# A change to a kernel

A Trainium2 kernel in Tile. Each change is traced through the code before it is run; then its result is given, and at the end why.

## The inputs

From the reference program:

~~~python
D_MODEL = 1024
BATCH = 1
SEQ = 1024
DEPTH = 1
D_RNN = D_MODEL
RG_HEADS = 4
RG_BLOCK = D_RNN // RG_HEADS
RG_C = 8.0
CONV4_WIDTH = 4
D_CONV = D_MODEL
CONV3_WIDTH = 3
D_FF = ((8 * D_MODEL + 3 * 256 - 1) // (3 * 256)) * 256
PLE_DIM = 256
EPS = 1e-6
IN_SPLITS = (D_RNN, D_RNN, D_CONV, D_CONV, D_CONV, D_MODEL, D_MODEL)
W_IN = sum(IN_SPLITS)
IN_OFFSETS = tuple(int(v) for v in np.cumsum(IN_SPLITS)[:-1])
kernel_name = "hybrid_rglru_shortconv_block"
_drawn_inputs = setup_inputs
def setup_inputs(seed: int = 0) -> dict:
    key = jax.random.key(seed)
    ks = jax.random.split(key, 20)
    def nrm(k, shape, fan_in):
        return jax.random.normal(k, shape, jnp.float32) * (fan_in ** -0.5)
    def gain(k, shape):
        return 1.0 + 0.05 * jax.random.normal(k, shape, jnp.float32)
    def bias(k, shape):
        return 0.02 * jax.random.normal(k, shape, jnp.float32)
    x = jax.random.normal(ks[0], (BATCH, SEQ, D_MODEL), jnp.float32)
    p = jax.random.normal(ks[1], (DEPTH, BATCH, SEQ, PLE_DIM), jnp.float32)
    g_mix = gain(ks[2], (DEPTH, D_MODEL))
    w_in = nrm(ks[3], (DEPTH, D_MODEL, W_IN), D_MODEL)
    conv4_w = nrm(ks[4], (DEPTH, CONV4_WIDTH, D_RNN), CONV4_WIDTH)
    conv4_b = bias(ks[5], (DEPTH, D_RNN))
    w_rg_r = nrm(ks[6], (DEPTH, RG_HEADS, RG_BLOCK, RG_BLOCK), RG_BLOCK)
    b_rg_r = bias(ks[7], (DEPTH, RG_HEADS, RG_BLOCK))
    w_rg_i = nrm(ks[8], (DEPTH, RG_HEADS, RG_BLOCK, RG_BLOCK), RG_BLOCK)
    b_rg_i = bias(ks[9], (DEPTH, RG_HEADS, RG_BLOCK))
    a_c = jax.random.uniform(ks[10], (DEPTH, D_RNN), jnp.float32, minval=0.9, maxval=0.999)
    a0 = a_c ** (1.0 / RG_C)
    lru_lambda = jnp.log(a0) - jnp.log1p(-a0)
    conv3_w = nrm(ks[11], (DEPTH, CONV3_WIDTH, D_CONV), CONV3_WIDTH)
    w_out = nrm(ks[12], (DEPTH, D_MODEL, D_MODEL), D_MODEL)
    g_ffn = gain(ks[13], (DEPTH, D_MODEL))
    w_gate_up = nrm(ks[14], (DEPTH, D_MODEL, 2 * D_FF), D_MODEL)
    w_down = nrm(ks[15], (DEPTH, D_FF, D_MODEL), D_FF)
    g_ple = gain(ks[16], (DEPTH, D_MODEL))
    w_ple_gate = nrm(ks[17], (DEPTH, D_MODEL, D_MODEL), D_MODEL)
    w_ple = nrm(ks[18], (DEPTH, PLE_DIM, D_MODEL), PLE_DIM)
    g_final = gain(ks[19], (D_MODEL,))
    return {"x": x, "p": p, "g_mix": g_mix, "w_in": w_in, "conv4_w": conv4_w,
            "conv4_b": conv4_b, "w_rg_r": w_rg_r, "b_rg_r": b_rg_r, "w_rg_i": w_rg_i,
            "b_rg_i": b_rg_i, "lru_lambda": lru_lambda, "conv3_w": conv3_w, "w_out": w_out,
            "g_ffn": g_ffn, "w_gate_up": w_gate_up, "w_down": w_down, "g_ple": g_ple,
            "w_ple_gate": w_ple_gate, "w_ple": w_ple, "g_final": g_final}
def setup_inputs(seed=0):
    import zlib
    import numpy as np
    out = dict(_drawn_inputs(seed))
    spreads = {}
    factors = {'b_rg_r': 62.554, 'b_rg_i': 38.711, 'g_ple': 7.587}
    for name, (base, spread) in spreads.items():
        noise = np.random.default_rng([zlib.crc32(name.encode()), seed]).standard_normal(out[name].shape)
        drawn = base * np.exp(spread * noise) if base else spread * noise
        out[name] = __import__('jax').numpy.asarray(drawn.astype(out[name].dtype))
    for name, factor in factors.items():
        out[name] = (out[name] * factor).astype(out[name].dtype)
    return out
~~~

## The kernel

This version passes the check below.

~~~python
from contextlib import ExitStack, nullcontext
import numpy as np
import concourse.bass as bass
import concourse.tile as tile
from concourse import mybir
from concourse.masks import make_identity
from concourse._compat import with_exitstack
F32 = mybir.dt.float32
F32R = mybir.dt.float32r
BF16 = mybir.dt.bfloat16
AF = mybir.ActivationFunctionType
ALU = mybir.AluOpType
P = 128
T = 1024
D = 1024
H = 512
DFF = 2816
NF = DFF // P
EPS = 1e-6
LEAD = 4
C_W4, C_B4, C_BR, C_BI, C_LAM, C_W3, C_GM, C_GF, C_GP, NCST = 0, 32, 40, 48, 56, 64, 88, 96, 104, 112
RX, RY, CB, CC, CX, GR, GC = range(7)
SECTION_ORDER = (RX, CC, CX, CB, GC, GR, RY)
PAIRS = [(h, s) for h in range(4) for s in SECTION_ORDER]
@with_exitstack
def kernel_body(ctx, tc, x, pT, w_in, w_gu, w_rg, w_out, w_down, w_pg, w_ple, cst, g_fin, out):
    nc = tc.nc
    def pool(st, name, bufs):
        return st.enter_context(tc.tile_pool(name=name, bufs=bufs, reuse_waits="tile"))
    cp = ctx.enter_context(tc.tile_pool(name="cp", bufs=1))
    ops = ctx.enter_context(tc.tile_pool(name="ops", bufs=7))
    sm = ctx.enter_context(tc.tile_pool(name="sm", bufs=2))
    ctx.enter_context(tc.tile_pool(name="line", bufs=1)).tile([P, 80], F32, name="line")
    pp = ctx.enter_context(tc.tile_pool(name="pp", bufs=8, space=bass.MemoryType.PSUM))
    m_d = tc.dram_tile([D, T], F32, name="m_d")
    act_d = tc.dram_tile([DFF, T], F32, name="act_d")
    x2_d = tc.dram_tile([T, D], F32, name="x2_d")
    x3_d = tc.dram_tile([T, D], F32, name="x3_d")
    pe_d = tc.dram_tile([T, D], F32, name="pe_d")
    def bank(name):
        return pp.tile([P, H], F32, tag="ps", name=name)
    def sooner(n):
        return tc.high_priority(offset=n) if n else nullcontext()
    ident = cp.tile([P, P], F32, name="ident")
    make_identity(nc, ident)
    cs = cp.tile([P, NCST], F32, name="cs")
    negc = cp.tile([P, 8], F32, name="negc")
    posc = cp.tile([P, 8], F32, name="posc")
    def col(c):
        return cs[:, c:c + 1]
    def split(hi, lo, src):
        nc.scalar.copy(hi, src)
        nc.vector.tensor_sub(lo, src, hi.bitcast(F32))
    def op_of(pieces, name):
        t = ops.tile([P, 2, 4, H], F32R, tag="op", name=name)
        k = 0
        for q in pieces:
            n = q.shape[1]
            split(t[:, 0, k:k + n], t[:, 1, k:k + n], q)
            k += n
        return t
    def each(fn, out, a, b):
        for o, i, j in zip(out, a, b):
            fn(o, i, j)
        return out
    add, sub = nc.vector.tensor_add, nc.vector.tensor_sub
    def halves(t, nk=4):
        return [t[:, 0:2], t[:, 2:nk]]
    def mm(ps, lhs, rhs, first, last, start):
        for n, (i, j) in enumerate(((1, 0), (0, 1), (0, 0))):
            nc.tensor.matmul(ps, lhs(i), rhs(j), start=start and first and n == 0,
                             stop=last and n == 2, skip_group_check=not start)
    def squares(ss, n, piece, jp):
        junk = jp.tile([P, D], BF16, tag="junk", name="junk", bufs=1)
        nc.scalar.activation(junk[:, :piece.shape[1]], piece, AF.Square, accum_out=ss[:, n:n + 1])
    root = [None]
    def rstd(ss, nb):
        v = sm.tile([P, nb], F32, name="rv")
        total = ss[:, 0:nb]
        for n in range(nb, ss.shape[1], nb):
            add(v, total, ss[:, n:n + nb])
            total = v
        nc.vector.tensor_scalar(out=v, in0=total, scalar1=1.0 / D, scalar2=EPS, op0=ALU.mult, op1=ALU.add)
        s = sm.tile([P, nb], F32, name="rs")
        root[0] = nc.scalar.sqrt(s, v)
        y = sm.tile([P, nb], F32, name="ry")
        nc.vector.reciprocal(y, s)
        t = sm.tile([P, nb], F32, name="rt")
        nc.vector.tensor_mul(t, y, y)
        nc.vector.scalar_tensor_tensor(out=t, in0=t, scalar=-0.5, in1=v, op0=ALU.mult, op1=ALU.mult)
        z = sm.tile([P, nb], F32, name="rz")
        nc.vector.scalar_tensor_tensor(out=z, in0=t, scalar=1.5, in1=y, op0=ALU.add, op1=ALU.mult)
        return z
    def scale_rows(xt, y, spread):
        for b in range(4):
            if spread:
                nc.vector.tensor_scalar_mul(xt[b], xt[b], y[:, b:b + 1])
            else:
                nc.scalar.activation(xt[b], xt[b], AF.Copy, scale=y[:, b:b + 1])
    def transposed(xt, kk):
        ps = bank("tp")
        for b in range(4):
            nc.tensor.transpose(ps[:, b * P:(b + 1) * P], xt[b][:, kk * P:(kk + 1) * P], ident)
        return ps
    def norm_half(xt, ss, gc, piece, spread):
        scale_rows(xt, rstd(ss, 4), spread)
        quarters = []
        for kh in range(2):
            q = [piece(), piece()]
            for k in range(4):
                kk = 4 * kh + k
                ps = transposed(xt, kk)
                dst = q[k // 2][:, k % 2]
                if spread and k % 2:
                    nc.vector.tensor_scalar_mul(dst, ps, col(gc + kk))
                else:
                    nc.scalar.activation(dst, ps, AF.Copy, scale=col(gc + kk))
            quarters.append(q)
        return quarters
    def right_operands(r11, r21, xt, ss, gc, piece, held=0):
        o = [op_of(r11, "b11"), op_of(r21, "b21")]
        banks = [bank("X") for _ in range(held)]
        for t in banks:
            nc.vector.memset(t[:, 0:1], 0.0)
        scale_rows(xt, rstd(ss, 4), True)
        second = []
        for kh in range(2):
            q = [piece(), piece()]
            for k in range(4):
                kk = 4 * kh + k
                ps = transposed(xt, kk)
                t = r11[k // 2][:, k % 2]
                nc.vector.scalar_tensor_tensor(out=t, in0=ps, scalar=col(gc + kk), in1=t,
                                               op0=ALU.mult, op1=ALU.subtract)
                nc.scalar.activation(q[k // 2][:, k % 2], ps, AF.Copy, scale=col(gc + kk))
            second.append(q)
            o.append(op_of(r11, "t%d" % (kh + 1)))
        r12, r22 = second
        with tc.high_priority(offset=-160):
            t3 = op_of(each(sub, r12, r22, r12), "t3")
            o.append(op_of(r22, "b22"))
            o.append(t3)
            o.append(op_of(each(sub, r21, r21, r11), "t4"))
        return o, banks
    def stream_pools(st):
        return {n: pool(st, n, bufs) for n, bufs in (("w1", 4), ("w2", 4), ("ws", 2), ("wp", 5), ("ev", 4), ("e0", LEAD), ("wq", 2))}
    def stream(pools, srcs, hops, banks, take, pump=lambda: None, ahead=2, early=0):
        n_pairs = len(srcs)
        order = (1, 2, 6, 5, 7, 3, 4)
        lead = min(LEAD, n_pairs)
        seq = [(q, i) for q in range(lead) for i in (1, 2)]
        slots = []
        for q in range(n_pairs):
            base = 5 * q if q < lead else 5 * (lead - 1) + 7 * (q - lead + 1)
            slots += [(base + 2 * n, q, i) for n, i in enumerate(order) if n > 1 or q >= lead]
        seq += [(q, i) for _, q, i in sorted(slots)]
        parts, dma = {}, [None]
        def part(q, i, j):
            if (q, i, j) not in parts:
                t = pools["w%d" % i].tile([P, 4, P], F32, tag="w", name="part")
                dma[0] = nc.sync.dma_start(out=t, in_=srcs[q][i - 1][:, 4 * (j - 1):4 * j])
                parts[q, i, j] = t
            return parts[q, i, j]
        def source(q, i):
            if i < 3:
                s = part(q, 1, i)
                if q < lead:
                    del parts[q, 1, i]
                return (s,)
            if i == 6:
                a11, a12, a21, a22 = (part(q, *ij) for ij in ((1, 1), (1, 2), (2, 1), (2, 2)))
                s1 = parts[q, 0, 0] = pools["ws"].tile([P, 4, P], F32, tag="ws", name="s1")
                add(s1, a21, a22)
                sub(a21, a11, a21)
                sub(a11, s1, a11)
                sub(a12, a12, a11)
            return (parts.pop((q, *{6: (1, 1), 5: (0, 0), 7: (2, 1), 3: (1, 2), 4: (2, 2)}[i])),)
        def high(s, k):
            t = pools["wq" if k >= 2 * lead and k % 7 > 4 else "wp"].tile([P, 2, 4, P], F32R, tag="wop", name="wop")
            nc.scalar.copy(t[:, 0], s)
            return t, s
        def low(t, s):
            sub(t[:, 1], s, t[:, 0].bitcast(F32))
            return t
        ready = [list(seq), [], [], []]
        def advance(n):
            for j, (fn, by) in reversed(list(enumerate(((source, 2), (high, 1), (low, 0))))):
                k = n + ahead + by
                if 0 <= k < len(seq):
                    with sooner(200 if k < 2 * lead else 0):
                        ready[j + 1].append(fn(*ready[j][k], *((k,) if j == 1 else ())))
        def keep(ps, name):
            t = pools["ev"].tile([P, H], F32, tag="ev", name=name)
            with tc.high_priority(offset=200):
                nc.scalar.copy(t, ps)
            return t
        right = dict(zip((1, 2, 5, 6, 3, 7, 4), hops))
        for n in range(-ahead - 2, 0):
            advance(n)
        X, Y, s1, p5, u2 = {}, {}, {}, {}, {}
        for n, (q, i) in enumerate(seq):
            advance(n)
            w = ready[3][n]
            if i == 1:
                ps = X[q] = banks.pop(0) if banks else bank("X")
            elif i == 2:
                ps = bank("Z")
            elif i == 5:
                ps = Y[q] = bank("Y")
            else:
                ps = (Y if i == 3 else X)[q]
            r = right[i]
            with sooner(150 if n < early else 0):
                for k in range(4):
                    mm(ps, lambda s: w[:, s, k, :], lambda s: r[:, s, k, :], k == 0, k == 3, i in (1, 2, 5))
            if i == 1:
                s1[q] = keep(ps, "s1")
            elif i == 2:
                take(q)(0, 0, ps, s1.pop(q))
            elif i == 5:
                p5[q] = keep(ps, "p5")
            elif i == 6:
                u2[q] = keep(ps, "u2")
            elif i == 3:
                take(q)(0, 1, ps, u2.pop(q))
            elif i == 7:
                take(q)(1, 1, ps, p5.pop(q))
            else:
                take(q)(1, 0, ps, None)
            pump()
        return dma[0].ins
    def deferred(work=()):
        due, count = [], [0]
        def later(n, fn):
            if n:
                due.append((count[0] + n, fn))
            else:
                fn()
        def pump():
            count[0] += 1
            now = [fn for n, fn in due if n <= count[0]]
            due[:] = [(n, fn) for n, fn in due if n > count[0]]
            for fn in now:
                fn()
            if work and next(work[0], False) is False:
                work.pop(0)
        def flush():
            while due or work:
                pump()
        return later, pump, flush
    def outer(a, b, s1, nk, acc, after=lambda i: None, mid=lambda: None):
        def prep(i):
            if i == 1:
                return op_of(a[0, 0], "a11"), op_of(b[0, 0], "b11")
            if i == 2:
                return op_of(a[0, 1], "a12"), op_of(b[1, 0], "b21")
            if i == 5:
                each(add, s1, a[1, 0], a[1, 1])
                each(sub, b[0, 0], b[0, 1], b[0, 0])
                return op_of(s1, "s1"), op_of(b[0, 0], "t1")
            if i == 6:
                each(sub, a[1, 0], a[0, 0], a[1, 0])
                each(sub, a[0, 0], s1, a[0, 0])
                each(sub, b[0, 0], b[1, 1], b[0, 0])
                return op_of(a[0, 0], "s2"), op_of(b[0, 0], "t2")
            if i == 3:
                each(sub, a[0, 1], a[0, 1], a[0, 0])
                return op_of(a[0, 1], "s4"), op_of(b[1, 1], "b22")
            if i == 7:
                each(sub, b[0, 1], b[1, 1], b[0, 1])
                return op_of(a[1, 0], "s3"), op_of(b[0, 1], "t3")
            each(sub, b[1, 0], b[1, 0], b[0, 0])
            return op_of(a[1, 1], "a22"), op_of(b[1, 0], "t4")
        order = (1, 2, 5, 6, 3, 7, 4)
        gives = {1: (0, 0), 2: (0, 0), 5: (1, 1), 6: (0, 1), 3: (0, 1), 7: (1, 1), 4: (1, 0)}
        queue = [prep(1), prep(2)]
        X = [bank("X") for _ in range(4)]
        Y = None
        for n, i in enumerate(order):
            ao, bo = queue.pop(0)
            if 0 < n < 5:
                queue.append(prep(order[n + 2]))
            if i == 2:
                banks = [bank("Z") for _ in range(4)]
            elif i == 5:
                banks = Y = [bank("Y") for _ in range(4)]
            else:
                banks = Y if i == 3 else X
            for tb in range(4):
                for k in range(nk):
                    mm(banks[tb], lambda s: ao[:, s, k, tb * P:(tb + 1) * P], lambda s: bo[:, s, k, :],
                       k == 0, k == nk - 1, i in (1, 2, 5))
                with tc.high_priority(offset=250):
                    acc(gives[i][0] * 4 + tb, gives[i][1], banks[tb])
            after(i)
            if i == 1:
                mid()
                queue.append(prep(5))
    def load(pieces, src, r0, c0, eng=nc.sync):
        for q in pieces:
            n = q.shape[1]
            eng.dma_start(out=q, in_=src[r0:r0 + n * P, c0:c0 + H].rearrange("(k p) t -> p k t", p=P))
            r0 += n * P
    class Frame:
        def __init__(self, st, name, nq):
            self.pq = pool(st, name + "q", nq)
            self.pb = pool(st, name + "b", 4)
            self.pj = pool(st, name + "j", 1)
            self.pa = pool(st, name + "a", 4)
            self.pr = pool(st, name + "r", 4)
        def q(self, name, nk=4):
            return halves(self.pq.tile([P, 4, H], F32, tag="q", name=name), nk)
        def xs(self, name="xt"):
            return [(self.pa if b < 4 else self.pb).tile([P, D], F32, tag="x", name=name) for b in range(8)]
        def r(self):
            return self.pr.tile([P, 2, H], F32, tag="r", name="r")
        def r_late(self):
            return self.pa.tile([P, 2, H], F32, tag="x", name="r_late")
    def x_pieces():
        for half, dh in ((0, 0), (1, 1), (0, 1), (1, 0)):
            for b in range(4 * half, 4 * half + 4):
                yield b, dh
    def load_x(src, xt, part=None):
        for b, dh in x_pieces():
            nc.sync.dma_start(out=xt[b][:, dh * H:(dh + 1) * H], in_=src[b * P:(b + 1) * P, dh * H:(dh + 1) * H])
    def stats():
        return [sm.tile([P, 8], F32, name="ss") for _ in range(2)]
    def residual(xt, ss, fr, last, store):
        def acc(b, dh, ps):
            piece = xt[b][:, dh * H:(dh + 1) * H]
            add(piece, ps, piece)
        def after(i):
            if not last:
                return
            half, dh = {3: (0, 1), 7: (1, 1), 4: (1, 0)}.get(i, (None, None))
            if half is None:
                return
            if i == 3:
                for b in range(4):
                    squares(ss[0], b, xt[b][:, 0:H], fr.pj)
                    nc.sync.dma_start(out=store[b * P:(b + 1) * P, 0:H], in_=xt[b][:, 0:H])
            for b in range(4 * half, 4 * half + 4):
                piece = xt[b][:, dh * H:(dh + 1) * H]
                squares(ss[half], 4 * dh + b % 4, piece, fr.pj)
                nc.sync.dma_start(out=store[b * P:(b + 1) * P, dh * H:(dh + 1) * H], in_=piece)
        return acc, after
    with ExitStack() as st:
        fr = Frame(st, "p0", 5)
        warm = sm.tile([P, 1], F32, name="warm", bufs=1)
        nc.vector.memset(warm, 1.0)
        nc.scalar.sqrt(warm, warm)
        prow, wple = fr.q("prow"), fr.q("wple")
        pl, wl = (ops.tile([P, 2, 4, H], F32R, tag="op", name=n) for n in ("o_p", "o_wple"))
        for h in range(2):
            for k in range(2):
                for t, o, src in ((prow, pl, pT), (wple, wl, w_ple)):
                    nc.sync.dma_start(out=t[h][:, k], in_=src[k * P:(k + 1) * P, h * H:(h + 1) * H])
                    split(o[:, 0, 2 * h + k], o[:, 1, 2 * h + k], t[h][:, k])
        xt = fr.xs()
        for b in range(8):
            nc.sync.dma_start(out=xt[b], in_=x[b * P:(b + 1) * P, :])
            if b == 0:
                nc.sync.dma_start(out=cs, in_=cst)
        ss = stats()
        def ple(dh, tbs=range(8)):
            for tb in tbs:
                ps = bank("ple")
                c = (tb % 4) * P
                for k in range(2):
                    mm(ps, lambda s: pl[:, s, 2 * (tb // 4) + k, c:c + P], lambda s: wl[:, s, 2 * dh + k, :],
                       k == 0, k == 1, True)
                t = fr.pj.tile([P, H], F32, tag="peo", name="peo", bufs=2)
                (nc.vector.tensor_copy if dh == 0 and tb < 4 else nc.scalar.copy)(t, ps)
                nc.sync.dma_start(out=pe_d[tb * P:(tb + 1) * P, dh * H:(dh + 1) * H], in_=t)
        ple(0)
        ple(1, range(4))
        for b in range(4):
            squares(ss[0], b, xt[b], fr.pj)
        r11, r21 = norm_half(xt[0:4], ss[0][:, 0:4], C_GM, fr.r, True)
        ple(1, range(4, 8))
        for b in range(4):
            squares(ss[1], b, xt[4 + b], fr.pj)
        hops, banks = right_operands(r11, r21, xt[4:8], ss[1][:, 0:4], C_GM, fr.r_late)
    with ExitStack() as st:
        sp = stream_pools(st)
        wp = sp["wp"]
        zp = pool(st, "zp", 7)
        tp = pool(st, "tp", 6)
        store = {}
        def ztile(name, early=False):
            return (sp["e0"].tile([P, 544], F32, tag="z", name=name)[:, 0:H + 4] if early
                    else zp.tile([P, H + 4], F32, tag="z", name=name))
        def ttile(name):
            return tp.tile([P, H], F32, tag="t", name=name)
        def gathered(dst, psum, sb):
            with tc.high_priority(offset=200):
                if sb is None:
                    nc.scalar.copy(dst, psum)
                else:
                    add(dst, psum, sb)
        def halo(sec, h, blk, width):
            a, b = store[sec, h, blk, 0], store[sec, h, blk, 1]
            nc.vector.memset(a[:, 4 - width:4], 0.0)
            nc.vector.tensor_copy(b[:, 4 - width:4], a[:, H + 4 - width:H + 4])
        def both(sec, h, blk):
            return (sec, h, blk, 0) in store and (sec, h, blk, 1) in store
        def recurrence(h):
            prev = [None, None]
            for half in range(2):
                xc, xo, rw, raw, gates, a = [], [], [], [], {}, []
                for blk in range(2):
                    c = 2 * h + blk
                    t = ttile("xc")
                    nc.scalar.activation(t, store[RX, h, blk, half][:, 4:H + 4], AF.Identity,
                                         scale=col(C_W4 + 24 + c), bias=col(C_B4 + c))
                    xc.append(t)
                for g in range(2):
                    t = sp["w2"].tile([P, 2, 256], F32, tag="w", name="rg_raw")
                    nc.sync.dma_start(out=t, in_=w_rg[h][:, g])
                    raw.append(t)
                def gate_high(g):
                    t = wp.tile([P, 2, 2, 256], F32R, tag="wop", name="rg_w")
                    nc.scalar.copy(t[:, 0], raw[g])
                    rw.append(t)
                def gate_low(g):
                    sub(rw[g][:, 1], raw[g], rw[g][:, 0].bitcast(F32))
                def gate_mm(g):
                    for blk in range(2):
                        ps = gates[blk, g] = bank("rg")
                        for it in range(2):
                            mm(ps, lambda s: rw[g][:, s, it, blk * P:(blk + 1) * P], lambda s: xo[it][:, s],
                               it == 0, it == 1, True)
                def gate_out(g):
                    for blk in range(2):
                        t = ttile("gate")
                        nc.scalar.activation(t, gates[blk, g], AF.Sigmoid, bias=col((C_BR, C_BI)[g] + 2 * h + blk))
                        gates[blk, g] = t
                yield
                for blk in range(2):
                    c = 2 * h + blk
                    xr, t = store.pop((RX, h, blk, half)), xc[blk]
                    for k in (2, 1, 0):
                        nc.vector.scalar_tensor_tensor(out=t, in0=xr[:, k + 1:k + 1 + H], scalar=col(C_W4 + 8 * k + c),
                                                       in1=t, op0=ALU.mult, op1=ALU.add)
                gate_high(0)
                yield
                for blk in range(2):
                    t = wp.tile([P, 2, H], F32R, tag="wop", name="xo")
                    nc.scalar.copy(t[:, 0], xc[blk])
                    xo.append(t)
                gate_low(0)
                yield
                for blk in range(2):
                    sub(xo[blk][:, 1], xc[blk], xo[blk][:, 0].bitcast(F32))
                gate_high(1)
                yield
                gate_mm(0)
                gate_low(1)
                yield
                gate_out(0)
                gate_mm(1)
                yield
                gate_out(1)
                for blk in range(2):
                    c = 2 * h + blk
                    r = gates[blk, 0]
                    t = ttile("a")
                    nc.scalar.activation(t, r, AF.Exp, scale=negc[:, c:c + 1])
                    nc.scalar.activation(r, r, AF.Tanh, scale=posc[:, c:c + 1])
                    a.append(t)
                yield
                squared = [bank("m2"), bank("m2")]
                for blk in range(2):
                    nc.vector.tensor_mul(xc[blk], xc[blk], gates[blk, 1])
                    nc.scalar.activation(squared[blk], a[blk], AF.Square)
                yield
                for blk in range(2):
                    r = gates[blk, 0]
                    nc.vector.scalar_tensor_tensor(out=r, in0=squared[blk], scalar=1.0, in1=r,
                                                   op0=ALU.add, op1=ALU.mult)
                yield
                for blk in range(2):
                    nc.scalar.sqrt(gates[blk, 0], gates[blk, 0])
                yield
                for blk in range(2):
                    nc.vector.tensor_mul(xc[blk], xc[blk], gates[blk, 0])
                    hs = ztile("hs", True)[:, 0:H]
                    nc.vector.tensor_tensor_scan(out=hs, data0=a[blk], data1=xc[blk],
                                                 initial=0.0 if half == 0 else prev[blk][:, H - 1:H],
                                                 op0=ALU.mult, op1=ALU.add)
                    prev[blk] = hs
                    store["h", h, blk, half] = hs
                yield
        def softplus():
            lam = cs[:, C_LAM:C_LAM + 8]
            def tiny(name):
                return sm.tile([P, 8], F32, name=name, bufs=1)
            neg, e, s, q, w = tiny("neg"), tiny("e"), tiny("s"), tiny("q"), tiny("w")
            nc.vector.tensor_scalar_mul(neg, lam, -1.0)
            nc.vector.tensor_tensor(out=w, in0=neg, in1=lam, op=ALU.max)
            with tc.issue_after(root[0].ins):
                nc.scalar.activation(e, w, AF.Exp, scale=-1.0)
            nc.vector.tensor_scalar_add(q, e, 2.0)
            nc.vector.reciprocal(q, q)
            nc.vector.tensor_mul(s, e, q)
            nc.vector.tensor_mul(q, s, s)
            nc.vector.memset(w, 1.0 / 19)
            for n in (17, 15, 13, 11, 9, 7, 5, 3, 1):
                nc.vector.tensor_mul(w, w, q)
                nc.vector.tensor_scalar_add(w, w, 1.0 / n)
            nc.vector.tensor_mul(w, w, s)
            nc.vector.tensor_scalar_mul(w, w, 2.0)
            nc.vector.tensor_scalar_max(neg, neg, 0.0)
            nc.vector.tensor_add(w, w, neg)
            nc.vector.tensor_scalar_mul(posc, w, 8.0)
            nc.vector.tensor_scalar_mul(negc, w, -8.0)
        work = []
        later, pump, flush = deferred(work)
        def need(key):
            while key not in store:
                next(work[0])
            return store[key]
        def gate_v(h, blk, half):
            key = h, blk, half
            if ("v", *key) not in store:
                return
            v = store["v", *key]
            for sec in (CB, GC):
                if (sec, *key) in store:
                    nc.vector.tensor_mul(v, v, store.pop((sec, *key)))
        def taker(h, sec):
            def take(blk, half, psum, sb):
                key = (h, blk, half)
                if sec in (RX, CC):
                    t = store[sec, *key] = ztile("z", h == 0 and blk == half == 0)
                    gathered(t[:, 4:H + 4], psum, sb)
                    if sec == RX and both(RX, h, blk):
                        halo(RX, h, blk, 3)
                        if both(RX, h, 1 - blk):
                            if h == 0:
                                softplus()
                            work.append(recurrence(h))
                    return
                t = ztile("z", h == 0 and sec in SECTION_ORDER[:LEAD])[:, 0:H]
                fn = {RY: AF.Gelu_apprx_tanh, GR: AF.Sigmoid, GC: AF.Sigmoid}.get(sec)
                if fn is not None and sb is None:
                    nc.scalar.activation(t, psum, fn)
                else:
                    gathered(t, psum, sb)
                    if fn is not None:
                        later(1, lambda: nc.scalar.activation(t, t, fn))
                later(2 if fn is not None else 1, lambda: use(t, *key))
            def use(t, *key):
                h, blk, half = key
                if sec == CX:
                    c = store.pop((CC, *key))
                    nc.vector.tensor_mul(c[:, 4:H + 4], c[:, 4:H + 4], t)
                    store[CX, *key] = c
                    if both(CX, h, blk):
                        halo(CX, h, blk, 2)
                        later(1, lambda: conv3(h, blk, 0))
                        later(2, lambda: conv3(h, blk, 1))
                elif sec in (CB, GC):
                    store[sec, *key] = t
                    gate_v(*key)
                elif sec == GR:
                    hs = need(("h", *key))
                    store["g", *key] = t
                    nc.vector.tensor_mul(t, t, hs)
                else:
                    v = store.pop(("v", *key))
                    nc.vector.tensor_mul(t, t, store.pop(("g", *key)))
                    add(v, v, t)
                    r0 = (2 * h + blk) * P
                    nc.sync.dma_start(out=m_d[r0:r0 + P, half * H:(half + 1) * H], in_=v)
            return take
        def conv3(h, blk, half):
            c = 2 * h + blk
            s = store.pop((CX, h, blk, half))
            v = ztile("v")[:, 0:H]
            nc.scalar.activation(v, s[:, 4:H + 4], AF.Copy, scale=col(C_W3 + 16 + c))
            def rest():
                for k in (1, 0):
                    nc.vector.scalar_tensor_tensor(out=v, in0=s[:, k + 2:k + 2 + H], scalar=col(C_W3 + 8 * k + c),
                                                   in1=v, op0=ALU.mult, op1=ALU.add)
                store["v", h, blk, half] = v
                gate_v(h, blk, half)
            later(1, rest)
        loaded = stream(sp, [w_in[s * 4 + h] for h, s in PAIRS], hops, banks, lambda n: taker(*PAIRS[n]), pump=pump, early=1)
        flush()
    def raw_pair(name):
        t = ops.tile([P, 2, 4, H], F32, tag="op", name=name)
        return t
    with ExitStack() as st:
        fr = Frame(st, "p2", 5)
        r1 = raw_pair("a11b11")
        a = {(0, 0): halves(r1[:, 0])}
        b = {(0, 0): halves(r1[:, 1])}
        with tc.issue_after(loaded):
            load(a[0, 0], m_d, 0, 0)
            load(b[0, 0], w_out, 0, 0)
        a[0, 1], b[1, 0] = fr.q("a12"), fr.q("b21")
        load(a[0, 1], m_d, H, 0)
        load(b[1, 0], w_out, H, 0, nc.gpsimd)
        xt = fr.xs()
        bc = raw_pair("bc")
        b[0, 1], b[1, 1] = halves(bc[:, 0]), halves(bc[:, 1])
        with tc.issue_after(loaded):
            load(b[0, 1], w_out, 0, H)
        a[1, 0], a[1, 1] = fr.q("a21"), fr.q("a22")
        load(a[1, 0], m_d, 0, H)
        load(a[1, 1], m_d, H, H)
        load_x(x, xt)
        load(b[1, 1], w_out, H, H)
        ss = stats()
        acc, after = residual(xt, ss, fr, True, x2_d)
        q_r = []
        def after2(i):
            after(i)
            if i == 3:
                q_r.extend(norm_half(xt[0:4], ss[0], C_GF, fr.r, False))
        outer(a, b, fr.q("s1"), 4, acc, after2)
        hops, banks = right_operands(*q_r, xt[4:8], ss[1], C_GF, fr.r_late, held=3)
    with ExitStack() as st:
        sp = stream_pools(st)
        ap = pool(st, "ap", 6)
        count = [0]
        held = {}
        later, pump, flush = deferred()
        def swiglu(f):
            def take(blk, half, psum, sb):
                t = psum
                if sb is not None:
                    count[0] += 1
                    t = (sp["e0"] if count[0] % 10 <= LEAD else ap).tile([P, H], F32, tag="a", name="a")
                    with tc.high_priority(offset=200):
                        add(t, psum, sb)
                if blk == 0:
                    nc.scalar.activation(t, t, AF.Silu)
                held[f, blk, half] = t
                if (f, 1 - blk, half) in held:
                    later(1 if sb is not None else 0, lambda: product(half))
            def product(half):
                r, u = held.pop((f, 0, half)), held.pop((f, 1, half))
                nc.vector.tensor_mul(r, u, r)
                nc.sync.dma_start(out=act_d[f * P:(f + 1) * P, half * H:(half + 1) * H], in_=r)
            return take
        loaded = stream(sp, [w_gu[f] for f in range(NF)], hops, banks, swiglu, pump)
        flush()
    with ExitStack() as st:
        fr = Frame(st, "p4", 5)
        chunks = ((0, 3), (6, 4), (14, 4))
        r1 = raw_pair("a11b11")
        qs = [fr.q(n) for n in ("a12", "b21", "a21", "a22", "s1")]
        bc = raw_pair("bc")
        xt = fr.xs()
        ss = stats()
        q_r = []
        for n, (f0, nk) in enumerate(chunks):
            k = [[q[0], q[1][:, 0:nk - 2]] for q in qs]
            a = {(0, 0): halves(r1[:, 0], nk), (0, 1): k[0], (1, 0): k[2], (1, 1): k[3]}
            b = {(0, 0): halves(r1[:, 1], nk), (1, 0): k[1], (0, 1): halves(bc[:, 0], nk), (1, 1): halves(bc[:, 1], nk)}
            r0, rh = f0 * P, nk * P
            with tc.issue_after(loaded):
                load(a[0, 0], act_d, r0, 0)
                load(b[0, 0], w_down, r0, 0)
            load(a[0, 1], act_d, r0 + rh, 0)
            load(b[1, 0], w_down, r0 + rh, 0, nc.gpsimd)
            with tc.issue_after(loaded):
                load(b[0, 1], w_down, r0, H)
            load(a[1, 0], act_d, r0, H, nc.gpsimd)
            load(a[1, 1], act_d, r0 + rh, H)
            if n == 0:
                load_x(x2_d, xt)
            load(b[1, 1], w_down, r0 + rh, H)
            acc, after = residual(xt, ss, fr, n == 2, x3_d)
            def after4(i):
                after(i)
                if n == 2 and i == 3:
                    q_r.extend(norm_half(xt[0:4], ss[0], C_GP, fr.r, False))
            outer(a, b, k[4], nk, acc, after4)
        raws = {(j, dh): fr.q("b") for dh in range(2) for j in range(2)}
        right = {}
        for dh in range(2):
            for j in range(2):
                load(raws[j, dh], w_pg, j * H, dh * H)
        def op_b(dh):
            for j in range(2):
                right[j, dh] = op_of(raws[j, dh], "b")
        def op_in_x(pieces, name):
            t = [[fr.pa.tile([P, 2, H], F32R, tag="x", name=name) for _ in range(2)] for _ in range(2)]
            for n, q in enumerate(pieces):
                split(t[0][n], t[1][n], q)
            return lambda s, k: t[s][k // 2][:, k % 2]
        def op_a(quarters):
            o = [op_of(quarters[0], "a")]
            return [lambda s, k: o[0][:, s, k], op_in_x(quarters[1], "a")]
        gf = fr.pj.tile([P, D], F32, tag="gf", name="gf")
        nc.sync.dma_start(out=gf, in_=g_fin)
        fin, fss = {}, {}
        def gate(b, dh, left, cuts=1, last=False):
            if b not in fin:
                t = fin[b] = fr.pq.tile([P, 2, D], F32, tag="q", name="fin")
                nc.sync.dma_start(out=t[:, 0], in_=x3_d[b * P:(b + 1) * P, :])
                nc.sync.dma_start(out=t[:, 1], in_=pe_d[b * P:(b + 1) * P, :])
                fss[b] = sm.tile([P, 3], F32, name="fss", bufs=4)
            c = (b % 4) * P
            width = H // cuts
            for cut in range(cuts):
                ps = bank("pg")[:, 0:width]
                r = slice(cut * width, (cut + 1) * width)
                for n, (i, j) in enumerate(((1, 0), (0, 1), (0, 0))):
                    for k in range(8):
                        nc.tensor.matmul(ps, left[k // 4](i, k % 4)[:, c:c + P], right[k // 4, dh][:, j, k % 4, r],
                                         start=n + k == 0, stop=n == 2 and k == 7)
                cols = slice(dh * H + cut * width, dh * H + (cut + 1) * width)
                xr, pr = fin[b][:, 0, cols], fin[b][:, 1, cols]
                t = nc.scalar.activation(ps, ps, AF.Sigmoid)
                if last and cut == cuts - 1:
                    with tc.issue_after(t.ins):
                        nc.scalar.sqrt(warm, warm)
                nc.vector.tensor_mul(pr, ps, pr)
                add(xr, xr, pr)
                squares(fss[b], dh + cut, xr, fr.pj)
                nc.vector.tensor_mul(xr, xr, gf[:, cols])
            if dh == 0:
                return
            y = rstd(fss[b][:, 0:1 + cuts], 1)
            for h in range(2):
                xr = fin[b][:, 0, h * H:(h + 1) * H]
                if h:
                    nc.scalar.activation(xr, xr, AF.Copy, scale=y)
                else:
                    nc.vector.tensor_scalar_mul(xr, xr, y)
                if last:
                    nc.sync.dma_start(out=out[b * P:(b + 1) * P, h * H:(h + 1) * H], in_=xr)
            if not last:
                nc.sync.dma_start(out=out[b * P:(b + 1) * P, :], in_=fin[b][:, 0])
        left0 = op_a(q_r)
        op_b(0)
        for b in range(2):
            gate(b, 0, left0)
        op_b(1)
        late = [p for n in ("r12", "r22") for p in fr.q(n)]
        q_late = norm_half(xt[4:8], ss[1], C_GP, lambda: late.pop(0), True)
        for b in range(2, 4):
            gate(b, 0, left0)
        left1 = [op_of(q_late[0], "a"), op_of(q_late[1], "a")]
        left1 = [lambda s, k, o=o: o[:, s, k] for o in left1]
        for b in range(4):
            gate(b, 1, left0)
        for b in range(4, 8):
            for dh in range(2):
                gate(b, dh, left1, 1 + (b == 7 and dh), b == 7 and dh)
def _columns(a):
    a = np.asarray(a).reshape(-1, 8, P)
    return a.transpose(2, 0, 1).reshape(P, -1)
def _pair_rows(w):
    n = w.shape[1]
    return np.ascontiguousarray(w.reshape(8, P, n, 2, P).transpose(2, 3, 1, 0, 4))
def _arrays(x, p, g_mix, w_in, conv4_w, conv4_b, w_rg_r, b_rg_r, w_rg_i, b_rg_i, lru_lambda, conv3_w, w_out,
            g_ffn, w_gate_up, w_down, g_ple, w_ple_gate, w_ple, g_final):
    c = np.ascontiguousarray
    n = lambda a: np.asarray(a)
    gu = n(w_gate_up)[0].reshape(D, 2, NF, P).transpose(0, 2, 1, 3)
    rg = np.stack([n(w_rg_r)[0], n(w_rg_i)[0]])
    return {
        "x": c(n(x)[0]),
        "pT": c(n(p)[0, 0].T),
        "w_in": _pair_rows(n(w_in)[0].reshape(D, 28, 2, P)),
        "w_gu": _pair_rows(gu),
        "w_rg": c(rg.reshape(2, 4, 2, P, 256).transpose(1, 3, 0, 2, 4)),
        "w_out": c(n(w_out)[0]),
        "w_down": c(n(w_down)[0]),
        "w_pg": c(n(w_ple_gate)[0]),
        "w_ple": c(n(w_ple)[0]),
        "cst": c(np.concatenate([_columns(n(a)[0]) for a in (conv4_w, conv4_b, b_rg_r, b_rg_i, lru_lambda, conv3_w,
                                                              g_mix, g_ffn, g_ple)], axis=1)),
        "g_fin": c(np.broadcast_to(n(g_final), (P, D))),
    }
def build(nc, arrays):
    args = [nc.dram_tensor(f"in_{k}", a.shape, mybir.dt.from_np(a.dtype), kind="ExternalInput").ap()
            for k, a in arrays.items()]
    out = nc.dram_tensor("out_0", (T, D), F32, kind="ExternalOutput").ap()
    with tile.TileContext(nc) as tc:
        kernel_body(tc, *args, out)
def kernel(**inputs):
    import concourse.bacc as bacc
    from concourse.bass_utils import run_bass_kernel_spmd as run
    arrays = _arrays(**inputs)
    nc = bacc.Bacc("TRN2", target_bir_lowering=False, num_devices=1, dynamic_dma_scratch_size=8192)
    build(nc, arrays)
    r = run(nc, [{f"in_{k}": a for k, a in arrays.items()}], core_ids=[0])
    return r.results[0]["out_0"].reshape(1, T, D)
~~~

## The check

Each version is built for the chip and then run in the instruction-level simulator with its race detector on. The run must end, and the outputs must be finite and agree with the reference within bounds. A version can fail by a data race, a semaphore race, a deadlock, NaN or inf, wrong values, a read of memory that it has not written, or a refusal by the build. The simulator fills memory that was never written with NaN and refuses most reads of bytes that still belong to an earlier tile. Tile gives a tile its slot at its first write; tiles of one tag take their slots in the order in which the code first writes them, while other ready work may be reordered; a deadlock over slots is found when the kernel is built. The race detector takes semaphore waits and drains, with what follows from them, as order. Queue order serves between TensorE's matmuls and transposes, except in the row-tile case below; on another engine it does not order a compute instruction's write after an earlier compute instruction's read, whatever the distance. It also counts as data races, when nothing orders them, two engines on one PSUM bank and 32-partition quadrant, reads included; two matmuls from different row tiles of one tiling mode into one bank and quadrant; and two Pool instructions in which different Q7 cores both read or both write the same 16 partitions, the cores being counted from each operand's start partition. A wait on an engine's compute instruction covers its earlier compute instructions. Most reads of SBUF or PSUM bytes last written under another tensor's name are refused, padding included.

## Change 1, to the kernel above

~~~diff
--- before.py
+++ after.py
@@ -67,9 +67,14 @@
     def halves(t, nk=4):
         return [t[:, 0:2], t[:, 2:nk]]
     def mm(ps, lhs, rhs, first, last, start):
-        for n, (i, j) in enumerate(((1, 0), (0, 1), (0, 0))):
-            nc.tensor.matmul(ps, lhs(i), rhs(j), start=start and first and n == 0,
-                             stop=last and n == 2, skip_group_check=not start)
+        return [nc.tensor.matmul(ps, lhs(i), rhs(j), start=start and first and n == 0,
+                                 stop=last and n == 2, skip_group_check=not start)
+                for n, (i, j) in enumerate(((1, 0), (0, 1), (0, 0)))]
+    def in_turn(groups):
+        for a, b in zip(groups, groups[1:]):
+            tc.add_manual_dep(b[0].ins, a[-1].ins.name,
+                              mybir.DependencyInfo(mybir.DependencyClass.NoSync, mybir.DependencyReason.DATA),
+                              reason="order of TensorE")
     def squares(ss, n, piece, jp):
         junk = jp.tile([P, D], BF16, tag="junk", name="junk", bufs=1)
         nc.scalar.activation(junk[:, :piece.shape[1]], piece, AF.Square, accum_out=ss[:, n:n + 1])
@@ -97,10 +102,11 @@
                 nc.vector.tensor_scalar_mul(xt[b], xt[b], y[:, b:b + 1])
             else:
                 nc.scalar.activation(xt[b], xt[b], AF.Copy, scale=y[:, b:b + 1])
+    turned = []
     def transposed(xt, kk):
         ps = bank("tp")
-        for b in range(4):
-            nc.tensor.transpose(ps[:, b * P:(b + 1) * P], xt[b][:, kk * P:(kk + 1) * P], ident)
+        turned.append([nc.tensor.transpose(ps[:, b * P:(b + 1) * P], xt[b][:, kk * P:(kk + 1) * P], ident)
+                       for b in range(4)])
         return ps
     def norm_half(xt, ss, gc, piece, spread):
         scale_rows(xt, rstd(ss, 4), spread)
@@ -144,7 +150,7 @@
         return o, banks
     def stream_pools(st):
         return {n: pool(st, n, bufs) for n, bufs in (("w1", 4), ("w2", 4), ("ws", 2), ("wp", 5), ("ev", 4), ("e0", LEAD), ("wq", 2))}
-    def stream(pools, srcs, hops, banks, take, pump=lambda: None, ahead=2, early=0):
+    def stream(pools, srcs, hops, banks, take, pump=lambda: None, ahead=2, made=None, turns=None):
         n_pairs = len(srcs)
         order = (1, 2, 6, 5, 7, 3, 4)
         lead = min(LEAD, n_pairs)
@@ -210,9 +216,15 @@
             else:
                 ps = (Y if i == 3 else X)[q]
             r = right[i]
-            with sooner(150 if n < early else 0):
+            front = made is not None and n < 2 * lead
+            with sooner(150 if front else 0):
+                g = []
                 for k in range(4):
-                    mm(ps, lambda s: w[:, s, k, :], lambda s: r[:, s, k, :], k == 0, k == 3, i in (1, 2, 5))
+                    g += mm(ps, lambda s: w[:, s, k, :], lambda s: r[:, s, k, :], k == 0, k == 3, i in (1, 2, 5))
+            if front:
+                made.append(g)
+                if n == 2 * lead - 1:
+                    in_turn(turns(made))
             if i == 1:
                 s1[q] = keep(ps, "s1")
             elif i == 2:
@@ -357,22 +369,29 @@
                     nc.sync.dma_start(out=t[h][:, k], in_=src[k * P:(k + 1) * P, h * H:(h + 1) * H])
                     split(o[:, 0, 2 * h + k], o[:, 1, 2 * h + k], t[h][:, k])
         xt = fr.xs()
+        xt = xt[4:] + xt[:4]
         for b in range(8):
             nc.sync.dma_start(out=xt[b], in_=x[b * P:(b + 1) * P, :])
             if b == 0:
                 nc.sync.dma_start(out=cs, in_=cst)
         ss = stats()
-        def ple(dh, tbs=range(8)):
-            for tb in tbs:
-                ps = bank("ple")
+        plg = []
+        def ple(dh, tbs, wide=False):
+            banks = {tb: bank("ple") for tb in tbs} if wide else {}
+            steps = [(tb, k) for k in range(2) for tb in tbs] if wide else [(tb, k) for tb in tbs for k in range(2)]
+            for tb, k in steps:
+                ps = banks[tb] if wide else banks.setdefault(tb, bank("ple")) if k == 0 else banks[tb]
                 c = (tb % 4) * P
-                for k in range(2):
-                    mm(ps, lambda s: pl[:, s, 2 * (tb // 4) + k, c:c + P], lambda s: wl[:, s, 2 * dh + k, :],
+                g = mm(ps, lambda s: pl[:, s, 2 * (tb // 4) + k, c:c + P], lambda s: wl[:, s, 2 * dh + k, :],
                        k == 0, k == 1, True)
+                plg.append(g)
+                if k == 0:
+                    continue
                 t = fr.pj.tile([P, H], F32, tag="peo", name="peo", bufs=2)
                 (nc.vector.tensor_copy if dh == 0 and tb < 4 else nc.scalar.copy)(t, ps)
                 nc.sync.dma_start(out=pe_d[tb * P:(tb + 1) * P, dh * H:(dh + 1) * H], in_=t)
-        ple(0)
+        ple(0, range(4), True)
+        ple(0, range(4, 8))
         ple(1, range(4))
         for b in range(4):
             squares(ss[0], b, xt[b], fr.pj)
@@ -380,7 +399,13 @@
         ple(1, range(4, 8))
         for b in range(4):
             squares(ss[1], b, xt[4 + b], fr.pj)
-        hops, banks = right_operands(r11, r21, xt[4:8], ss[1][:, 0:4], C_GM, fr.r_late)
+        spare = []
+        def r_late():
+            if not spare:
+                t = ops.tile([P, 2, 4, H], F32, tag="op", name="r_late")
+                spare.extend(halves(t[:, 1]) + halves(t[:, 0]))
+            return spare.pop()
+        hops, banks = right_operands(r11, r21, xt[4:8], ss[1][:, 0:4], C_GM, r_late)
     with ExitStack() as st:
         sp = stream_pools(st)
         wp = sp["wp"]
@@ -586,7 +611,10 @@
                 store["v", h, blk, half] = v
                 gate_v(h, blk, half)
             later(1, rest)
-        loaded = stream(sp, [w_in[s * 4 + h] for h, s in PAIRS], hops, banks, lambda n: taker(*PAIRS[n]), pump=pump, early=1)
+        def turns(made):
+            t, e = list(turned[:16]), list(plg)
+            return (e[:24] + t[:8] + e[24:25])
+        loaded = stream(sp, [w_in[s * 4 + h] for h, s in PAIRS], hops, banks, lambda n: taker(*PAIRS[n]), pump=pump, made=[], turns=turns)
         flush()
     def raw_pair(name):
         t = ops.tile([P, 2, 4, H], F32, tag="op", name=name)
~~~

### Trace

1. The hunks in order.
- `mm` now returns its three matmuls as a list. `in_turn` adds a NoSync edge between neighbouring groups.
- `transposed` records its four transposes in `turned`.
- `stream` swaps `early` for `made`/`turns`.
- Inside `stream`, the raised priority covers n < 8 instead of n < 1, and `in_turn(turns(made))` runs at n = 7.
- `xt = xt[4:] + xt[:4]` swaps pools `pa` and `pb` between the row halves in the first frame.
- `ple` gains a `wide` form with four banks of tag "ps" and the k loop outermost. It fills `plg`.
- `r_late` of the first frame moves from `pa` to one tile of `ops`, tag "op" (7 slots).
- `turns` picks `e[:24] + t[:8] + e[24:25]`.

2. `mm`. The comprehension runs n = 0, 1, 2 over (1,0), (0,1), (0,0) at once, so `lhs(i)` and `rhs(j)` are evaluated with the current k. The start flag is still `start and first and n == 0`. The callers in `outer` and `gate_mm` ignore the result. `.ins` is an attribute already read on an engine call's result (`root[0].ins`, `t.ins`). Nothing else changes here.

3. Direction of the edges. `tc.add_manual_dep(b[0].ins, a[-1].ins.name, ...)` makes the later group's first matmul the "from" side. `issue_after` describes its edge in the same way, to the earlier instruction from the later one, so b follows a. Could the edge come too late? Scheduling happens at the exit of the TileContext, and `in_turn` runs during tracing.

4. Do the edges close a cycle? `plg` fills as follows: `ple(0, range(4), True)` gives 8 groups (0 to 7), `ple(0, range(4, 8))` gives 8 to 15, and `ple(1, range(4))` gives 16 to 23. Then `norm_half` makes transposes 0 to 7, after which `ple(1, range(4, 8))` gives 24 to 31. `right_operands` adds transposes 8 to 15. At n = 7 of the first stream, `turned` therefore has 16 entries and `plg` 32. The list is groups 0..23, transposes 0..7, group 24, which is exactly code order. `made` is passed but not used in the result. All 32 edges point backwards in code, as do slot orders and data dependencies, so no cycle can form from them. Some neighbours share a bank, such as groups 8 and 9 (tb 4, k 0 and 1). Both are on TensorE with full 128 rows, so queue order serves and a NoSync edge loses nothing.

5. `ple` wide, first trips. `banks` holds four "ps" tiles. The steps are (0,0), (1,0), (2,0), (3,0), (0,1), ..., (3,1). Step (0,0) starts its bank with `pl[:, s, 0]` and `wl[:, s, 0]`. Step (0,1) adds `pl[:, s, 1]` and `wl[:, s, 1]` and stops. Four accumulation groups are open at once: does one start clear another's written bits? The Trainium skill's page on PSUM says that a first matmul clears the bits of one 2 KiB bank on the quadrants it writes. Each group has its own [128, 512] fp32 bank, so the other three keep their bits. `if k == 0: continue` leaves one copy per tb, taken after its k = 1 group. The slices of `pl` and `wl` are split per (h, k) before use, and Tile tracks those accesses.

6. `ple` narrow. The conditional parses as `banks[tb]` if wide, else `setdefault` at k = 0, else `banks[tb]`. At k = 0 `bank` is called once and stored, and k = 1 reads the same one. With tbs = 4..7, index 2·1+k selects blocks 2 and 3 of `pl`, as before. The last trip, tb 7 with dh = 1, reads `pl` block 3 and `wl` block 3. All 16 (tb, dh) outputs of `pe_d` are still written: dh 0 for 0..3 and 4..7, dh 1 for 0..3 and 4..7.

7. PSUM slots. In code order the wide four take four of 8, then come four narrow tiles, four more, eight "tp", four "ple" and eight "tp". Each later tile waits only on the readers of an earlier one. At most four are held open by design, and their readers follow directly. There is no shortage.

8. The swap of `xt`. Rows 0..3 now sit in `pb` (4 slots) and rows 4..7 in `pa` (4 slots). Both pools hold [P, 1024] F32. `xt[b]` is loaded from `x[b * P...]` after the swap, so contents and indices agree. `norm_half(xt[0:4])` and `right_operands(..., xt[4:8])` use the reordered list. Does anything else still take from `pa` in this frame? Only `fr.r_late` did, and it is no longer called there, so no fifth "x" tile waits on rows 4..7.

9. Without the swap and with the old `r_late`, slots came from dead rows. The new `r_late` draws on `ops`, so the 7 slots need a walk. First writes in order: o_p, o_wple, b11, b21, r_late (first "q" activation at kh = 0), t1, t2. That fills seven. t3 waits for a release of `o_p` or `o_wple`, whose last readers are the matmuls of `ple(1, range(4, 8))`, earlier in code. b22 takes the other. t4 is the tenth tile and needs r_late's slot. The readers of r_late are `each(sub, r12, r22, r12)`, the split for t3 and the split for b22, all written before t4's `op_of`. t4 itself reads only `r21` and `r11` from `pr`. So t4 does not wait on itself.

10. At the end b11, b21, t1, t2, b22, t3 and t4 are live: seven tiles, seven slots. The next tag "op" tile is `a11b11` of the following frame, after the stream's reads, unchanged.

11. Contents of `r_late`. `spare` is [t[:,1,0:2], t[:,1,2:4], t[:,0,0:2], t[:,0,2:4]]. Pops give t[:,0,2:4] and t[:,0,0:2] at kh = 0, then t[:,1,2:4] and t[:,1,0:2] at kh = 1. Could an empty `spare` make a second tile? Four pops use exactly the four entries. Each quarter is [P, 2, H] and is written at `[:, k % 2]` for k = 0..3 before any read, so no old bytes of the slot are read. The quarters are disjoint. The tile is F32, 16 KiB per partition, the same as the F32R tiles, and `raw_pair` already mixes the two in this tag. SBUF size does not grow.

12. Next frame's pools over the old ones. The stream pools w1, w2, ws and wp span 8+8+4+20 = 40 KiB over `pq`. ev and e0 then cover `pb` and pass its end slightly, and wq and zp reach `pa`. Their first writes wait for rows in those pools, whose readers all precede the stream in code. No reader of `xt` waits on the stream, so the swap only shifts when those writes may start.

13. `stream` priority. `front` is true for n = 0..7 of the first stream. Priority does not drop dependencies: X's first write (i = 1) still needs its slot in "ps" order, and `keep` still reads after its group. Seq entries 0..7 are (q, 1), (q, 2), all with start true. The second stream passes `pump` positionally and leaves `made` at None, so `front` is false, as `early=0` gave. At n = 7 `2 * lead - 1` equals 7, so `in_turn` runs once.

14. Weighing. Values are unchanged apart from order of issue; in the wide form each bank still adds k = 0 then k = 1. The riskiest new access is t4's write into the slot of `r_late` with seven slots full. It is closed by `o.append(op_of(r22, "b22"))` standing before the t4 line, the last read of that tile. The second risk, the manual edges, is closed by `e[:24] + t[:8] + e[24:25]` being code order. The remaining doubt is a check on four open groups, which lie in separate banks. The forecast is that the version passes.

Verdict before the run: it passes the check (chance of passing: 88 in 100).

### Result

The version passed the check.

## Why change 1 passed

A near version deadlocked:

~~~text
DeadlockException: Deadlock detected!
Tile wop_594 (needed by I-595, InstTensorCopy from kernel.py::186) is waiting for a slot of tag 'wop' (without tag= or offset=, a tile's tag is its name) of pool 'wp' (bufs=5); all of that tag's slots are held by wop_539, wop_544, wop_549, wop_554, wop_574.
Tile part_638 (needed by I-639, InstDMACopy from kernel.py::167) is waiting for a slot of tag 'w' of pool 'w1' (bufs=4); all of that tag's slots are held by part_576, part_596, part_616, part_636.
Tile part_808 (needed by I-809, InstDMACopy from kernel.py::167) is waiting for a slot of tag 'w' of pool 'w2' (bufs=4); all of that tag's slots are held by part_640, part_642, part_708, part_710.
[cut]
~~~

From that version to this one:

~~~diff
--- before.py
+++ after.py
@@ -614,5 +614,5 @@
         def turns(made):
             t, e = list(turned[:16]), list(plg)
-            return (e[:22] + t[:4] + e[22:24])
+            return (e[:24] + t[:8] + e[24:25])
         loaded = stream(sp, [w_in[s * 4 + h] for h, s in PAIRS], hops, banks, lambda n: taker(*PAIRS[n]), pump=pump, made=[], turns=turns)
         flush()
~~~

The easiest place to break is the list given to `in_turn`. Each NoSync edge makes the later group's first matmul follow the earlier group. Tiles of one tag are first written in code order, which is a stated rule of the builder, and `ple` and `transposed` both take banks of tag "ps".

In code, groups 16 to 23 of `plg` come from `ple(1, range(4))`. The transposes of `norm_half` follow, then group 24. `return (e[:24] + t[:8] + e[24:25])` is exactly that order, so its 32 edges agree with slot order and data order.

The near version returned `e[:22] + t[:4] + e[22:24]`. Groups 22 and 23 fill the bank of tb 3, and group 22 is its first write. The edge held group 22 behind `t[3]`, while the first write of the bank for `t[0]` had to come after group 22's bank. Neither could go first.

The printed message names only `wop` in `wp` and `part` in `w1` and `w2`, and it is cut. Those are likely consequences: the stream's matmuls need later "ps" banks, so they never run and never free their weights. The differing line is the only change between the two versions.

On a chip. No chip run of this version is shown, and a pass in the simulator leaves that open.

The trace in hindsight. The forecast was right. Step 4 decided it: it listed groups 0..23, transposes 0..7 and group 24, found code order, and said that slot orders point backwards as well. Recounted: 8+8+8+8 = 32 groups in `plg`, 8+8 = 16 entries in `turned`, 33 listed groups and 32 edges. Step 9's ten "op" tiles in seven slots also hold.



Step 12 assumed that pools lie in memory in the order opened, and step 3 inferred the edge's direction from `issue_after`; neither is printed outright. The pass settles for the simulator step 14's doubt about four open groups. Step 14 ranked the slot of `r_late` above the manual edges; the near version's deadlock lies in the edges.

To carry over. When manual order edges are added between TensorE groups whose tiles share a tag, write out the listed order beside the order of first writes in code. A group that makes the first write of its tile, listed after one whose tile is first written later in that tag, closes a cycle.
